# A change to a kernel

A Trainium2 kernel in Tile for eight cores. Each change is traced through the code before it is run; then its result is given, and at the end why.

## The inputs

From the reference program:

~~~python
D_MODEL = 2048
BATCH = 1
SEQ = 512
DEPTH = 1
CHUNK = 64
N_META = 16
PAD_LEAD = CHUNK - N_META
EPS = 1e-6
SSD_HEADS = 32
SSD_HEAD_DIM = 64
D_SSD = SSD_HEADS * SSD_HEAD_DIM
SSD_GROUPS = 8
SSD_HEADS_PER_GROUP = SSD_HEADS // SSD_GROUPS
D_STATE = 128
CONV_WIDTH = 4
D_CONV = D_SSD + 2 * SSD_GROUPS * D_STATE
ATT_Q_HEADS = 16
ATT_KV_HEADS = 4
ATT_REP = ATT_Q_HEADS // ATT_KV_HEADS
ATT_HEAD_DIM = 64
D_ATT = ATT_Q_HEADS * ATT_HEAD_DIM
D_KV = ATT_KV_HEADS * ATT_HEAD_DIM
WINDOW = 128
WINDOW_CHUNKS = WINDOW // CHUNK
BAND = (WINDOW_CHUNKS + 1) * CHUNK
ROPE_THETA = 10000.0
D_MIX = D_SSD + D_ATT
D_IN_PROJ = D_SSD + D_CONV + SSD_HEADS + D_ATT + 2 * D_KV + D_ATT
kernel_name = "hymba_ssd_swa_sink_streaming_layer"
_drawn_inputs = setup_float32
def setup_float32(seed: int = 0) -> dict:
    key = jax.random.key(0)
    ks = jax.random.split(key, 14)
    f32 = jnp.float32
    x = jax.random.normal(ks[0], (BATCH, SEQ, D_MODEL), f32)
    meta_tokens = jax.random.normal(ks[1], (N_META, D_MODEL), f32)
    norm_pre_w = 1.0 + 0.01 * jax.random.normal(ks[2], (DEPTH, D_MODEL), f32)
    w_in = jax.random.normal(ks[3], (DEPTH, D_MODEL, D_IN_PROJ), f32) * D_MODEL ** -0.5
    conv_w = jax.random.normal(ks[4], (DEPTH, CONV_WIDTH, D_CONV), f32) * CONV_WIDTH ** -0.5
    conv_b = 0.02 * jax.random.normal(ks[5], (DEPTH, D_CONV), f32)
    dt0 = jnp.exp(jax.random.uniform(ks[6], (DEPTH, SSD_HEADS), f32,
                                     minval=math.log(1e-3), maxval=math.log(1e-1)))
    dt_bias = dt0 + jnp.log(-jnp.expm1(-dt0))
    a_log = jnp.log(jax.random.uniform(ks[7], (DEPTH, SSD_HEADS), f32, minval=1.0, maxval=16.0))
    d_skip = 1.0 + 0.01 * jax.random.normal(ks[8], (DEPTH, SSD_HEADS), f32)
    ssd_norm_w = 1.0 + 0.01 * jax.random.normal(ks[9], (DEPTH, D_SSD), f32)
    attn_sinks = 0.5 * jax.random.normal(ks[10], (DEPTH, ATT_Q_HEADS), f32)
    w_out = jax.random.normal(ks[11], (DEPTH, D_MIX, D_MODEL), f32) * D_MIX ** -0.5
    norm_post_w = 1.0 + 0.01 * jax.random.normal(ks[12], (DEPTH, D_MODEL), f32)
    return {"x": x, "meta_tokens": meta_tokens, "norm_pre_w": norm_pre_w, "w_in": w_in,
            "conv_w": conv_w, "conv_b": conv_b, "dt_bias": dt_bias, "a_log": a_log,
            "d_skip": d_skip, "ssd_norm_w": ssd_norm_w, "attn_sinks": attn_sinks,
            "w_out": w_out, "norm_post_w": norm_post_w}
def setup_float32(seed=0):
    import zlib
    import numpy as np
    out = dict(_drawn_inputs(seed))
    spreads = {}
    factors = {'norm_pre_w': 5.152,
     'd_skip': 64.0,
     'ssd_norm_w': 63.424,
     'attn_sinks': 8.0,
     'norm_post_w': 46.9,
     'conv_b': 8.0}
    for name, (base, spread) in spreads.items():
        noise = np.random.default_rng([zlib.crc32(name.encode()), seed]).standard_normal(out[name].shape)
        drawn = base * np.exp(spread * noise) if base else spread * noise
        out[name] = __import__('jax').numpy.asarray(drawn.astype(out[name].dtype))
    for name, factor in factors.items():
        out[name] = (out[name] * factor).astype(out[name].dtype)
    return out
def setup_inputs():
    return {k: jnp.asarray(v).astype(jnp.bfloat16) for k, v in setup_float32(0).items()}
~~~

## The kernel

This version passes the check below. Lines that stand in the diff are not repeated here, as marked.

~~~python
import ml_dtypes
import numpy as np
import concourse.bass as bass
from concourse import mybir
F32 = mybir.dt.float32
BF = mybir.dt.bfloat16
ACTF = mybir.ActivationFunctionType
ALU = mybir.AluOpType
AX = mybir.AxisListType
EPS = 1e-6
NK = 16
NT = 4
META = 16
SEQ = 512
TOK = SEQ + META
C_Z, C_XS, C_B, C_C, C_DT, C_Q, C_K, C_V, C_G = 0, 2048, 4096, 5120, 6144, 6176, 7200, 7456, 7712
def input_shard_spec():
    eight = ("core_a", "core_b", "hbm")
    return {
        "dt_bias": (None, eight),
        "a_log": (None, eight),
        "d_skip": (None, eight),
        "attn_sinks": (None, eight),
        "ssd_norm_w": (None, eight),
    }
def _constants():
    p = np.arange(128)
    ident = np.eye(128)
    triu = (p[:, None] <= p[None, :]).astype(np.float64)
    strict = (p[:, None] > p[None, :]).astype(np.float64)
    key = np.arange(256)[None, :]
    late = (p >= 64)[:, None]
    bad0 = ((key >= 16) & (key < 128)) | (~late & (key >= 192))
    bad = (~late & (key >= 192)) | (late & (key < 64))
    mask0, mask = np.where(bad0, -30000.0, 0.0), np.where(bad, -30000.0, 0.0)
# ... lines 36 to 45 stand in the diff
    for t in range(NT):
        pos[:, t] = META + 128 * t + p
# ... lines 48 to 113 stand in the diff
    for lo, n, col in ((C_B - 2048, 128, 0), (C_C - 2048, 128, 128), (0, 256, 256)):
        G.dma_start(out=rows[0:4, col:col + n], in_=cvw[:, bass.ds(lo + pidg * n, n)])
        G.dma_start(out=rows[4:5, col:col + n], in_=cvb[:, bass.ds(lo + pidg * n, n)])
    G.dma_start(out=rows[5:6, 256:512], in_=ins["ssd_norm_w"][:, :])
    small = sb.tile([128, 16], BF, name="small")
    G.dma_start(out=small[:, 0:4], in_=ins["dt_bias"][:, :].partition_broadcast(128))
# ... lines 120 to 143 stand in the diff
    G.memset(onesb[:], 1.0)
    kt = sb.tile([128, 128 + SEQ], BF, name="kt")
    G.memset(kt[:, 0:128], 0.0)
    qt = [sb.tile([128, SEQ], BF, name=f"qt{h}") for h in range(2)]
    G.memset(qt[0][64:128, :], 0.0)
    G.memset(qt[1][0:64, :], 0.0)
# ... lines 150 to 156 stand in the diff
    def bank(tag, shape, dt=F32):
        return ps.tile(shape, dt, name=tag, tag=tag, bufs={"tp": 2, "acc": 3, "s": 3}[tag])
    nw = sb.tile([128, 16], F32, name="nw")
    pw = sb.tile([128, 4, 6], F32, name="pw")
    hnT = sb.tile([128, NK, TOK], BF, name="hnT")
# ... lines 162 to 169 stand in the diff
        V.tensor_copy(nw[:], p[:])
    def setup_params():
        p = bank("tp", [128, 4, 6], BF)
# ... lines 173 to 178 stand in the diff
        col = 128 * t
        for half in range(2):
            p = bank("tp", [128, 8, 128], BF)
            for j in range(8):
                k = 8 * half + j
                T.transpose(p[:, j, 0:n], src[:, 128 * k:128 * k + 128], ident[0:n, 0:n])
# ... lines 185 to 191 stand in the diff
    rec = [sb.tile([128, 2048], BF, name=f"rec{t}") for t in range(NT)]
    junk, junk2 = rec[2], rec[3]
    scrap = sb.tile([128, 512], BF, name="scrap")
    def sumsq(t):
        n = 128 if t < NT else META
        src = xt[t] if t < NT else xm
        if t % 2 == 0:
            act(junk[0:n, :], src[:], ACTF.Square, accum_out=ss[0:n, t:t + 1])
# ... lines 200 to 236 stand in the diff
    dAhf = sb.tile([128, 5, 4], F32, name="dAhf")
    dAlf = sb.tile([128, 5, 4], F32, name="dAlf")
    ecd = sb.tile([128, 2, 5, 4], F32, name="ecd")
    negsink = sb.tile([128, 2], F32, name="negsink")
    sink = sb.tile([128, 2], F32, name="sink")
    dsk = sb.tile([128, 2, 128], BF, name="dsk")
    rbc = sb.tile([128, TOK], F32, name="rbc")
    def dt_batch():
        tmp = [sb.tile([128, 5, 4], F32, name=f"dtt{i}") for i in range(4)]
        aneg = sb.tile([128, 4], F32, name="aneg")
        act(aneg[:], small[:, 4:8], ACTF.Exp)
        bc = lambda ap: ap.unsqueeze(1).broadcast_to([128, 5, 4])
        V.tensor_tensor(tmp[0][:], dtr[:], bc(small[:, 0:4]), ALU.add)
        V.scalar_tensor_tensor(tmp[1][:], tmp[0][:], -1.0, tmp[0][:], ALU.mult, ALU.max)
        act(tmp[2][:], tmp[1][:], ACTF.Exp, scale=-1.0)
        act(tmp[3][:], tmp[2][:], ACTF.Ln, bias=1.0)
        V.scalar_tensor_tensor(dt[:], tmp[0][:], 0.0, tmp[3][:], ALU.max, ALU.add)
        dA = sb.tile([128, 5, 4], F32, name="dA")
        V.scalar_tensor_tensor(dA[:], dt[:], -1.0, bc(aneg[:]), ALU.mult, ALU.mult)
        V.tensor_copy(dAh[:], dA[:])
        V.tensor_tensor(dAl[:], dA[:], dAh[:], ALU.subtract)
        V.tensor_copy(dAhf[:], dAh[:])
        V.tensor_copy(dAlf[:], dAl[:])
        V.tensor_copy(sink[:], small[:, 12:14])
        V.tensor_scalar(negsink[:], small[:, 12:14], -1.0, None, ALU.mult)
        for a in range(2):
            V.tensor_tensor(
                dsk[:, a, :].rearrange("p (r c) -> p r c", r=2),
                ident[:].rearrange("p (r c) -> p r c", r=2),
                small[:, 8 + 2 * a:10 + 2 * a].unsqueeze(2).broadcast_to([128, 2, 64]),
                ALU.mult,
            )
    def cums():
        p = bank("s", [128, 2, 5, 4])
        fl = lambda a: a.rearrange("p t r -> p (t r)")
        for i, m in enumerate((triu, onesb[:])):
            T.matmul(p[:, i].rearrange("p t r -> p (t r)"), m, fl(dAh[:]), start=True, stop=False)
            T.matmul(p[:, i].rearrange("p t r -> p (t r)"), m, fl(dAl[:]), start=False, stop=True)
        act(ecd[:], p[:], ACTF.Exp)
    def rstd_bc():
        p = bank("s", [128, SEQ])
        pm = bank("s", [128, META])
        for t in range(5):
            n = 128 if t < NT else META
            d = wk.tile([128, 128], F32, name="diag")
            V.tensor_scalar(d[0:n, 0:n], ident[0:n, 0:n], rstd[0:n, t:t + 1], None, ALU.mult)
            dst = p[:, 128 * t:128 * t + 128] if t < NT else pm[:]
            T.matmul(dst, ones[0:n, :], d[0:n, 0:n], start=True, stop=True)
        V.tensor_copy(rbc[:, 0:SEQ], p[:])
        V.tensor_copy(rbc[:, SEQ:TOK], pm[:])
    xb = [sb.tile([128, TOK], BF, name=f"xb{c}") for c in range(4)]
    def project_x(c):
        p = bank("acc", [128, SEQ])
        pm = bank("s", [128, META])
        for k in range(NK):
            w = wx[:, k, 128 * c:128 * c + 128]
            T.matmul(p[:], w, hnT[:, k, 0:SEQ], start=k == 0, stop=k == NK - 1)
            T.matmul(pm[:], w, hnT[:, k, SEQ:TOK], start=k == 0, stop=k == NK - 1)
            if k % 4 == 3 and k != NK - 1:
                yield
        V.tensor_tensor(u[c][:, 3:19], pm[:], rbc[:, SEQ:TOK], ALU.mult)
        V.tensor_tensor(u[c][:, 19:3 + TOK], p[:], rbc[:, 0:SEQ], ALU.mult)
        v = wk.tile([128, TOK], F32, name="cv")
        act(v[:], u[c][:, 0:TOK], ACTF.Identity, scale=pw[:, c, 0:1], bias=pw[:, c, 4:5])
# ... lines 301 to 312 stand in the diff
        p = bank("tp", [128, 2, 128], BF)
        if t < NT:
            T.transpose(p[:, 0, :], qkb[t][:, 0:128], ident[:])
        T.transpose(p[:, 1, 0:n], qkb[t][0:n, 128:256], ident[0:n, 0:n])
        if t < NT:
            c = slice(128 * t, 128 * t + 128)
            S.copy(qt[0][0:64, c], p[0:64, 0, :])
            S.copy(qt[1][64:128, c], p[64:128, 0, :])
            V.tensor_copy(kt[:, 128 + 128 * t:256 + 128 * t], p[:, 1, :])
        else:
            V.tensor_copy(kt[:, 0:n], p[:, 1, 0:n])
    def att2(t):
        p = bank("s", [128, 2, 256])
        m = mask0 if t == 0 else mask
        for h in range(2):
            T.matmul(p[:, h, :], qt[h][:, 128 * t:128 * t + 128], kt[:, 128 * t:128 * t + 256], start=True, stop=False)
            T.matmul(p[:, h, :], ident[:], m, start=False, stop=True)
        mx = wk.tile([128, 2], F32, name="mx")
        V.tensor_reduce(mx[:], p[:], AX.X, ALU.max)
        nm = wk.tile([128, 2], F32, name="nm")
        V.scalar_tensor_tensor(nm[:], mx[:], -0.125, negsink[:], ALU.mult, ALU.min)
        pe = wk.tile([128, 2, 256], BF, name="pe")
        rs = wk.tile([128, 2], F32, name="rs")
        for h in range(2):
            act(pe[:, h, :], p[:, h, :], ACTF.Exp, scale=0.125, bias=nm[:, h:h + 1], accum_out=rs[:, h:h + 1])
        es = wk.tile([128, 2], F32, name="es")
        V.tensor_tensor(es[:], sink[:], nm[:], ALU.add)
        act(es[:], es[:], ACTF.Exp)
        V.tensor_tensor(rs[:], rs[:], es[:], ALU.add)
        rd = wk.tile([128, 2], F32, name="rd", bufs=4)
        V.reciprocal(rd[:], rs[:])
        st["att", t] = pe, rd
    def att3(t):
        pe, rd = st["att", t]
        p = bank("tp", [128, 4, 128], BF)
        for h in range(2):
            for i in range(2):
                T.transpose(p[:, 2 * h + i, :], pe[:, h, 128 * i:128 * i + 128], ident[:])
        pt = wk.tile([128, 4, 128], BF, name="pt")
        S.copy(pt[:], p[:])
        st["pt", t] = pt
    def att4(t):
        _, rd = st["att", t]
        pt = st["pt", t]
        p = bank("s", [128, 2, 64])
        for h in range(2):
# ... lines 359 to 377 stand in the diff
    def seg(t):
# ... lines 379 to 385 stand in the diff
        act(E[t][:], p[:], ACTF.Exp)
    bx = lambda ap, n=128: ap.unsqueeze(2).broadcast_to([n, 4, 64])
    def ssd_meta():
        n = META
        rh = wk.tile([128, 2, 4], BF, name="mrh")
        p = bank("s", [128, 4])
        T.matmul(p[0:n, :], strict[0:n, 0:n], dAh[0:n, 4, :], start=True, stop=False)
        T.matmul(p[0:n, :], strict[0:n, 0:n], dAl[0:n, 4, :], start=False, stop=True)
        de = wk.tile([128, 4], F32, name="mde")
        act(de[0:n, :], p[0:n, :], ACTF.Exp)
        V.tensor_tensor(de[0:n, :], de[0:n, :], dt[0:n, 4, :], ALU.mult)
        q = bank("tp", [128, 3, 128], BF)
        for i, c in enumerate((2, 3, 0)):
            T.transpose(q[0:n, i, :], xb[c][:, 0:n], ident[:])
        xd = wk.tile([128, 256], BF, name="mxd")
        V.tensor_tensor(xd[0:n, :].rearrange("p (r c) -> p r c", r=4), q[0:n, 0:2, :].rearrange("p a (r c) -> p (a r) c", r=2), bx(de[0:n, :], n), ALU.mult)
        bt = wk.tile([128, 128], BF, name="mbt")
        V.tensor_copy(bt[0:n, :], q[0:n, 2, :])
        p2 = bank("s", [128, 256])
        T.matmul(p2[:], bt[0:n, :], xd[0:n, :], start=True, stop=True)
        V.tensor_copy(hst[0][:].rearrange("p r c -> p (r c)"), p2[:])
        S.copy(hsb[0][:], p2[:])
    def ssd1(t):
        lo = META + 128 * t
        q = bank("tp", [128, 3, 128], BF)
        for i, c in enumerate((2, 3, 0)):
            T.transpose(q[:, i, :], xb[c][:, lo:lo + 128], ident[:])
        xd = wk.tile([128, 256], BF, name="xd")
        V.tensor_tensor(xd[:].rearrange("p (r c) -> p r c", r=4), q[:, 0:2, :].rearrange("p a (r c) -> p (a r) c", r=2), bx(dt[:, t, :]), ALU.mult)
        bt = wk.tile([128, 128], BF, name="bt")
        S.copy(bt[:], q[:, 2, :])
        xe = wk.tile([128, 256], BF, name="xe")
        V.tensor_tensor(xe[:].rearrange("p (r c) -> p r c", r=4), xd[:].rearrange("p (r c) -> p r c", r=4), E[t][:, :, 127:128].broadcast_to([128, 4, 64]), ALU.mult)
        p = bank("s", [128, 128])
        T.matmul(p[:], xb[0][:, lo:lo + 128], xb[1][:, lo:lo + 128], start=True, stop=True)
        cb = wk.tile([128, 128], BF, name="cb")
        V.tensor_tensor(cb[:], p[:], triu, ALU.mult)
        M = wk.tile([128, 4, 128], BF, name="M")
        V.tensor_tensor(M[:], E[t][:], cb[:].unsqueeze(1).broadcast_to([128, 4, 128]), ALU.mult)
        st["ssd", t] = xd, bt, xe, M
    def ssd2(t):
        lo = META + 128 * t
        xd, bt, xe, M = st["ssd", t]
        p = bank("s", [128, 2, 256])
        for a in range(2):
            T.matmul(p[:, 0, 128 * a:128 * a + 128], xb[2 + a][:, lo:lo + 128], dsk[:, a, :], start=True, stop=False, skip_group_check=True)
            for r in (2 * a, 2 * a + 1):
                T.matmul(p[:, 0, 64 * r:64 * r + 64], M[:, r, :], xd[:, 64 * r:64 * r + 64], start=False, stop=True, skip_group_check=True)
        T.matmul(p[:, 1, :], xb[1][:, lo:lo + 128], hsb[t][:], start=True, stop=True, skip_group_check=True)
        if t < NT - 1:
            p2 = bank("s", [128, 256])
            T.matmul(p2[:], bt[:], xe[:], start=True, stop=True)
            G.tensor_tensor(hst[t + 1][:], hst[t][:], bx(ecd[:, 1, t, :]), ALU.mult)
            V.tensor_tensor(hst[t + 1][:], hst[t + 1][:], p2[:].rearrange("p (r c) -> p r c", r=4), ALU.add)
            V.tensor_copy(hsb[t + 1][:], hst[t + 1][:].rearrange("p r c -> p (r c)"))
        y = wk.tile([128, 256], F32, name="y")
# ... lines 442 to 459 stand in the diff
        for i in range(2):
            V.tensor_scalar(mixT[t][:, i, :], q[:, i, :], pw[:, 2 + i, 5:6], None, ALU.mult)
        S.copy(mixT[t][:, 2, :], q[:, 2, :])
    fin = [sb.tile([128, 256], BF, name=f"fin{t}") for t in range(NT)]
    gat = xt
    same = sb.tile([128, 128], F32, name="same")
    def out_proj(t, cc):
        part = wk.tile([128, 2048], BF, name="part")
        for c in range(4):
            p = bank("acc", [128, 512])
            for k in range(3):
                T.matmul(p[:], mixT[t][:, k, :], wo[:, k, 512 * c:512 * c + 512], start=k == 0, stop=k == 2)
            dst = part[:, 512 * c:512 * c + 512]
            if c % 2 == 0:
                S.copy(dst, p[:])
            else:
                V.tensor_copy(dst, p[:])
        inc = cc.remote_dma_broadcast_einops(rec[t][:], part[:], remote_sem=cc.sems[t], rearrange="R (S j) c -> S (R j) c")
        cc.wait_inc(cc.sems[t], 16, acquire=[rec[t][:]])
    def finish(t, cc):
        p = bank("s", [128, 256])
        for g in range(8):
            T.matmul(p[:], sel[:, g, :], rec[t][:, 256 * g:256 * g + 256], start=g == 0, stop=g == 7)
        s2 = wk.tile([128, 2], F32, name="s2")
# ... lines 484 to 553 stand in the diff
            finish(3, cc)
~~~

## The check

Each version is built for the chip and then run in the instruction-level simulator with its race detector on. The run must end, and the outputs must be finite and agree with the reference within bounds. A version can fail by a data race, a semaphore race, a deadlock, NaN or inf, wrong values, a read of memory that it has not written, or a refusal by the build. The simulator fills memory that was never written with NaN and refuses most reads of bytes that still belong to an earlier tile. Tile gives a tile its slot at its first write; tiles of one tag take their slots in the order in which the code first writes them, while other ready work may be reordered; a deadlock over slots is found when the kernel is built. The race detector takes semaphore waits and drains, with what follows from them, as order. Queue order serves between TensorE's matmuls and transposes, except in the row-tile case below; on another engine it does not order a compute instruction's write after an earlier compute instruction's read, whatever the distance. It also counts as data races, when nothing orders them, two engines on one PSUM bank and 32-partition quadrant, reads included; two matmuls from different row tiles of one tiling mode into one bank and quadrant; and two Pool instructions in which different Q7 cores both read or both write the same 16 partitions, the cores being counted from each operand's start partition. A wait on an engine's compute instruction covers its earlier compute instructions. Most reads of SBUF or PSUM bytes last written under another tensor's name are refused, padding included.

## Change 1, to the kernel above

~~~diff
--- before.py
+++ after.py
@@ -36,10 +36,12 @@
     sel = np.zeros((128, 8, 128))
     for g in range(8):
         for q in range(128):
-            sel[q, g, g * 16 + q % 16] = 1.0
-    same = (p[:, None] % 16 == p[None, :] % 16).astype(np.float64)
-    early = np.concatenate([ident], 1)
-    late_c = np.concatenate([triu, strict, mask0, mask, sel.reshape(128, -1), same], 1)
+            sel[q, g, (q % 16) * 8 + g] = 1.0
+    same = (p[:, None] // 8 == p[None, :] // 8).astype(np.float64)
+    pick = np.zeros((128, 128))
+    pick[:8] = p[None, :] % 8 == np.arange(8)[:, None]
+    one = np.concatenate([triu, strict, mask0, mask], 1)
+    two = np.concatenate([sel.reshape(128, -1), same, pick], 1)
     half = 32
     inv = 10000.0 ** (-np.arange(half) / half)
     pos = np.zeros((128, 5))
@@ -48,66 +50,79 @@
     pos[:, 4] = p
     ang = pos[:, :, None] * inv[None, None, :]
     cos, sin = np.cos(ang), np.sin(ang)
-    rope = np.concatenate([cos, cos, -sin, sin], 2)
-    return (
-        early.astype(ml_dtypes.bfloat16),
-        late_c.astype(ml_dtypes.bfloat16),
-        rope.reshape(128, -1).astype(np.float32),
-    )
+    rope = np.concatenate([cos, -sin, sin], 2)
+    b = ml_dtypes.bfloat16
+    return ident.astype(b), one.astype(b), two.astype(b), rope.reshape(128, -1).astype(np.float32)
 def kernel(tc, ins, outs):
     nc = tc.nc
     out = outs[0]
-    early_np, late_np, rope_np = _constants()
-    d_early = nc.inline_tensor(early_np, name="k_early")
-    d_late = nc.inline_tensor(late_np, name="k_late")
-    d_rope = nc.inline_tensor(rope_np, name="k_rope")
+    consts = [nc.inline_tensor(a, name=f"k_const{i}") for i, a in enumerate(_constants())]
     with (
         tc.sbuf_pool(name="sb", bufs=1) as sb,
         tc.sbuf_pool(name="wk", bufs=2) as wk,
         tc.psum_pool(name="ps", bufs=1) as ps,
     ):
-        _body(tc, nc, ins, out, d_early, d_late, d_rope, sb, wk, ps)
-def _body(tc, nc, ins, out, d_early, d_late, d_rope, sb, wk, ps):
+        _body(tc, nc, ins, out, consts, sb, wk, ps)
+def _body(tc, nc, ins, out, consts, sb, wk, ps):
+    d_ident, d_one, d_two, d_rope = consts
     V, S, G, T = nc.vector, nc.scalar, nc.gpsimd, nc.tensor
     act = S.activation
-    S.preload_act_table_set("natural_log_exp_and_others")
+    S.preload_act_table_set("exp_and_others")
     x = ins["x"][0]
     w_in = ins["w_in"][0].rearrange("(k p) c -> p k c", p=128)
     w_out = ins["w_out"][0]
+    load = nc.sync.dma_start
     ident = sb.tile([128, 128], BF, name="ident")
-    S.dma_start(out=ident[:], in_=d_early[:, :])
+    S.dma_start(out=ident[:], in_=d_ident[:, :])
     nw_rows = sb.tile([16, 128], BF, name="nw_rows")
     S.dma_start(out=nw_rows[:], in_=ins["norm_pre_w"][0].rearrange("(k p) -> k p", p=128))
-    xt = []
-    for t in range(NT):
-        one = sb.tile([128, 2048], BF, name=f"x{t}")
-        S.dma_start(out=one[:], in_=x[128 * t:128 * t + 128, :])
-        xt.append(one)
+    xt = [sb.tile([128, 2048], BF, name=f"x{t}") for t in range(NT)]
     xm = sb.tile([META, 2048], BF, name="xm")
-    S.dma_start(out=xm[:], in_=ins["meta_tokens"][:, :])
+    def load_x(t):
+        load(out=xt[t][:], in_=x[128 * t:128 * t + 128, :])
+    wz = sb.tile([128, NK, 256], BF, name="wz")
+    wx = sb.tile([128, NK, 512], BF, name="wx")
+    wdt = sb.tile([128, NK, 4], BF, name="wdt")
+    wq = sb.tile([128, NK, 384], BF, name="wq")
+    wo = sb.tile([128, 3, 2048], BF, name="wo")
+    xres = sb.tile([128, NT, 256], BF, name="xres")
+    one = sb.tile([128, 768], BF, name="one")
+    two = sb.tile([128, 1280], BF, name="two")
+    rope = sb.tile([128, 5, 96], F32, name="rope")
+    load_x(0)
     pid = nc.sync.partition_id()
     pidg = nc.gpsimd.partition_id()
-    wq = sb.tile([128, NK, 260], BF, name="wq")
-    for h in range(2):
-        ks = slice(8 * h, 8 * h + 8)
-        nc.sync.dma_start(out=wq[:, ks, 0:128], in_=w_in[:, ks, bass.ds(C_Q + pid * 128, 128)])
-        nc.sync.dma_start(out=wq[:, ks, 128:192], in_=w_in[:, ks, bass.ds(C_K + (pid // 2) * 64, 64)])
-        nc.sync.dma_start(out=wq[:, ks, 192:256], in_=w_in[:, ks, bass.ds(C_V + (pid // 2) * 64, 64)])
-        nc.sync.dma_start(out=wq[:, ks, 256:260], in_=w_in[:, ks, bass.ds(C_DT + pid * 4, 4)])
-    wx = sb.tile([128, NK, 512], BF, name="wx")
-    nc.sync.dma_start(out=wx[:, :, 0:128], in_=w_in[:, :, bass.ds(C_B + pid * 128, 128)])
-    nc.sync.dma_start(out=wx[:, :, 128:256], in_=w_in[:, :, bass.ds(C_C + pid * 128, 128)])
-    nc.sync.dma_start(out=wx[:, :, 256:512], in_=w_in[:, :, bass.ds(C_XS + pid * 256, 256)])
-    wz = sb.tile([128, NK, 384], BF, name="wz")
-    nc.sync.dma_start(out=wz[:, :, 0:256], in_=w_in[:, :, bass.ds(C_Z + pid * 256, 256)])
-    nc.sync.dma_start(out=wz[:, :, 256:384], in_=w_in[:, :, bass.ds(C_G + pid * 128, 128)])
-    wo = sb.tile([128, 3, 2048], BF, name="wo")
-    nc.sync.dma_start(out=wo[:, 0:2, :], in_=w_out[bass.ds(pid * 256, 256), :].rearrange("(k p) c -> p k c", p=128))
-    nc.sync.dma_start(out=wo[:, 2, :], in_=w_out[bass.ds(2048 + pid * 128, 128), :])
-    xres = sb.tile([128, NT, 256], BF, name="xres")
-    for t in range(NT):
-        for g in range(8):
-            pass
+    def load_w(dst, col, n, unit, who=None):
+        who = pid if who is None else who
+        load(out=dst, in_=w_in[:, unit, bass.ds(col + who * n, n)])
+    ha, hb, al = slice(0, 8), slice(8, 16), slice(0, 16)
+    load_w(wz[:, ha, :], C_Z, 256, ha)
+    load_x(1)
+    load_w(wz[:, hb, :], C_Z, 256, hb)
+    load_x(2)
+    load_x(3)
+    load(out=xm[:], in_=ins["meta_tokens"][:, :])
+    load_w(wx[:, ha, 256:512], C_XS, 256, ha)
+    load_w(wx[:, hb, 256:512], C_XS, 256, hb)
+    load_w(wdt[:], C_DT, 4, al)
+    load(out=one[:], in_=d_one[:, :])
+    load_w(wx[:, :, 0:128], C_B, 128, al)
+    load_w(wx[:, :, 128:256], C_C, 128, al)
+    load_w(wq[:, :, 256:320], C_K, 64, al, pid // 2)
+    load_w(wq[:, :, 320:384], C_V, 64, al, pid // 2)
+    load_w(wq[:, :, 0:128], C_Q, 128, al)
+    load(out=rope[:], in_=d_rope[:, :].rearrange("p (t c) -> p t c", t=5))
+    load_w(wq[:, :, 128:256], C_G, 128, al)
+    load(out=wo[:, 0:2, :], in_=w_out[bass.ds(pid * 256, 256), :].rearrange("(k p) c -> p k c", p=128))
+    load(out=wo[:, 2, :], in_=w_out[bass.ds(2048 + pid * 128, 128), :])
+    load(out=two[:], in_=d_two[:, :])
+    load(
+        out=xres[:],
+        in_=x.rearrange("(t r j) (g c) -> r (j g) t c", t=NT, r=8, g=8)[bass.ds(pid, 1)].rearrange("r p t c -> (r p) t c"),
+    )
+    triu, strict = one[:, 0:128], one[:, 128:256]
+    mask0, mask = one[:, 256:512], one[:, 512:768]
+    sel = two[:, 0:1024].rearrange("p (g c) -> p g c", g=8)
     rows = sb.tile([6, 512], BF, name="rows")
     G.memset(rows[:], 0.0)
     cvw, cvb = ins["conv_w"][0], ins["conv_b"]
@@ -120,24 +135,15 @@
     G.dma_start(out=small[:, 4:8], in_=ins["a_log"][:, :].partition_broadcast(128))
     G.dma_start(out=small[:, 8:12], in_=ins["d_skip"][:, :].partition_broadcast(128))
     G.dma_start(out=small[:, 12:14], in_=ins["attn_sinks"][:, :].partition_broadcast(128))
-    late = sb.tile([128, 128 * 15], BF, name="late")
-    G.dma_start(out=late[:], in_=d_late[:, :])
-    triu, strict = late[:, 0:128], late[:, 128:256]
-    mask0, mask = late[:, 256:512], late[:, 512:768]
-    sel = late[:, 768:1792].rearrange("p (g c) -> p g c", g=8)
-    same_bf = late[:, 1792:1920]
-    rope = sb.tile([128, 5, 128], F32, name="rope")
-    G.dma_start(out=rope[:], in_=d_rope[:, :].rearrange("p (t c) -> p t c", t=5))
-    wpost = sb.tile([128, 256], BF, name="wpost")
-    npw = ins["norm_post_w"][0].rearrange("(g c) -> g c", g=8)
-    for g in range(8):
-        G.dma_start(out=wpost[16 * g:16 * g + 16, :], in_=npw[g:g + 1, :].partition_broadcast(16))
-        G.dma_start(
-            out=xres[16 * g:16 * g + 16, :, :],
-            in_=x[:, 256 * g:256 * g + 256].rearrange("(t r j) c -> r j t c", t=NT, r=8)[bass.ds(pidg, 1)].rearrange("r j t c -> (r j) t c"),
-        )
-    eps = sb.tile([128, 1], F32, name="eps")
-    G.memset(eps[:], EPS)
+    wp_rows = sb.tile([8, 256], BF, name="wp_rows")
+    G.dma_start(out=wp_rows[:], in_=ins["norm_post_w"][0].rearrange("(g c) -> g c", g=8))
+    wpost = sb.tile([128, 256], F32, name="wpost")
+    mhalf = sb.tile([128, 8], F32, name="mhalf")
+    G.memset(mhalf[:], -0.5)
+    def rsqrt(dst, src, scale):
+        n, m = src.shape
+        V.tensor_scalar(dst, src, scale, EPS, ALU.mult, ALU.add)
+        G.tensor_tensor(dst, dst, mhalf[0:n, 0:m], ALU.pow)
     ones = sb.tile([128, 128], F32, name="ones")
     G.memset(ones[:], 1.0)
     onesb = sb.tile([128, 128], BF, name="onesb")
@@ -150,7 +156,6 @@
     vt = sb.tile([128, 5, 64], BF, name="vt")
     G.memset(vt[:, 0, :], 0.0)
     dtr = sb.tile([128, 5, 4], F32, name="dtr")
-    G.memset(dtr[:], 0.0)
     u = [sb.tile([128, 3 + TOK], F32, name=f"u{c}") for c in range(4)]
     for c in range(4):
         G.memset(u[c][:, 0:3], 0.0)
@@ -162,8 +167,9 @@
     ss = sb.tile([128, 5], F32, name="ss")
     rstd = sb.tile([128, 5], F32, name="rstd")
     hr = sb.tile([128, 5], F32, name="hr")
-    lnt = sb.tile([128, 5], F32, name="lnt")
     G.memset(ss[:], 1.0)
+    G.memset(rstd[:], 1.0)
+    G.memset(hr[:], 1.0)
     def setup_nw():
         p = bank("tp", [128, 16], BF)
         T.transpose(p[:], nw_rows[:], ident[0:16, 0:16])
@@ -173,6 +179,7 @@
         for c in range(4):
             T.transpose(p[:, c, :], rows[:, 128 * c:128 * c + 128], ident[0:6, 0:6])
         V.tensor_copy(pw[:], p[:])
+        V.tensor_scalar(pw[:, :, 0:5], p[:, :, 0:5], 0.5, None, ALU.mult)
     def transpose_x(t):
         n = 128 if t < NT else META
         src = xt[t] if t < NT else xm
@@ -185,7 +192,7 @@
             for j in range(8):
                 k = 8 * half + j
                 dst = hnT[:, k, col:col + n]
-                if j % 5 in (0, 2, 4):
+                if j % 2 == 0:
                     act(dst, p[:, j, 0:n], ACTF.Copy, scale=nw[:, k:k + 1])
                 else:
                     V.tensor_scalar(dst, p[:, j, 0:n], nw[:, k:k + 1], None, ALU.mult)
@@ -200,37 +207,56 @@
         else:
             V.scalar_tensor_tensor(junk2[0:n, :], src[:], 1.0, src[:], ALU.mult, ALU.mult, accum_out=ss[0:n, t:t + 1])
         c = slice(t, t + 1)
-        act(lnt[0:n, c], ss[0:n, c], ACTF.Ln, scale=1.0 / 2048, bias=eps[0:n, :])
-        act(rstd[0:n, c], lnt[0:n, c], ACTF.Exp, scale=-0.5)
-    qkb = {}
+        rsqrt(rstd[0:n, c], ss[0:n, c], 1.0 / 2048)
+        V.tensor_scalar(hr[0:n, c], rstd[0:n, c], 0.5, None, ALU.mult)
+    qkb, gate = {}, {}
+    mix = [sb.tile([128, 3, 128], BF, name=f"mix{t}") for t in range(NT)]
     def project_q(t):
         n = 128 if t < NT else META
-        lo = 0 if t < NT else 128
-        p = bank("acc", [128, 260])
+        lo = 0 if t < NT else 256
+        p = bank("acc", [128, 384])
         for k in range(NK):
-            T.matmul(p[0:n, lo:260], hnT[:, k, 128 * t:128 * t + n], wq[:, k, lo:260], start=k == 0, stop=k == NK - 1)
-        s = wk.tile([128, 260], F32, name="qs")
-        act(s[0:n, lo:260], p[0:n, lo:260], ACTF.Copy, scale=rstd[0:n, t:t + 1])
+            T.matmul(p[0:n, lo:384], hnT[:, k, 128 * t:128 * t + n], wq[:, k, lo:384], start=k == 0, stop=k == NK - 1)
+            if t < NT and k in (5, 10):
+                yield
         slot = t + 1 if t < NT else 0
-        G.tensor_copy(vt[0:n, slot, :], s[0:n, 192:256])
-        G.tensor_copy(dtr[0:n, t, :], s[0:n, 256:260])
+        s = wk.tile([128, 3, 64], F32, name="qs")
+        act(s[0:n, 2, :], p[0:n, 256:320], ACTF.Copy, scale=rstd[0:n, t:t + 1])
+        if t < NT:
+            act(s[0:n, 0:2, :].rearrange("p a c -> p (a c)"), p[0:n, 0:128], ACTF.Copy, scale=rstd[0:n, t:t + 1])
+        V.tensor_scalar(vt[0:n, slot, :], p[0:n, 320:384], rstd[0:n, t:t + 1], None, ALU.mult)
         h0 = 0 if t < NT else 2
-        q3 = s[0:n, 0:192].rearrange("p (h e d) -> p h e d", h=3, e=2)[:, h0:3]
         nh = 3 - h0
+        q3 = s[0:n].rearrange("p h (e d) -> p h e d", e=2)[:, h0:3]
         a = wk.tile([128, 3, 2, 32], F32, name="ra")
         b = wk.tile([128, 3, 2, 32], F32, name="rb")
-        r = rope[0:n, t, :].rearrange("p (f d) -> p f d", f=4)
+        r = rope[0:n, t, :].rearrange("p (f d) -> p f d", f=3)
         bc = lambda ap: ap.unsqueeze(1).broadcast_to([n, nh, 32])
         for e in range(2):
             G.tensor_tensor(a[0:n, h0:3, e, :], q3[:, :, e, :], bc(r[:, 0, :]), ALU.mult)
-            G.tensor_tensor(b[0:n, h0:3, e, :], q3[:, :, 1 - e, :], bc(r[:, 2 + e, :]), ALU.mult)
-        o = wk.tile([128, 256], BF, name="qkb", bufs=5)
-        if t < NT:
-            V.tensor_tensor(o[0:n, 0:192], a[0:n].rearrange("p h e d -> p (h e d)"), b[0:n].rearrange("p h e d -> p (h e d)"), ALU.add)
-        else:
-            V.tensor_tensor(o[0:n, 128:192], a[0:n, 2].rearrange("p e d -> p (e d)"), b[0:n, 2].rearrange("p e d -> p (e d)"), ALU.add)
+            G.tensor_tensor(b[0:n, h0:3, e, :], q3[:, :, 1 - e, :], bc(r[:, 1 + e, :]), ALU.mult)
+        o = wk.tile([128, 256], BF, name="qkb", bufs=3)
+        fl = lambda w: w[0:n].rearrange("p h e d -> p (h e d)")[:, 64 * h0:192]
+        V.tensor_tensor(o[0:n, 64 * h0:192], fl(a), fl(b), ALU.add)
         V.tensor_copy(o[0:n, 192:256], o[0:n, 128:192])
         qkb[t] = o
+        if t < NT:
+            th = wk.tile([128, 128], F32, name="gth")
+            act(th[:], p[:, 128:256], ACTF.Tanh, scale=hr[:, t:t + 1])
+            gs = wk.tile([128, 128], F32, name="ggs")
+            act(gs[:], p[:, 128:256], ACTF.Copy, scale=hr[:, t:t + 1])
+            gt = wk.tile([128, 128], F32, name="ggt", bufs=3)
+            V.scalar_tensor_tensor(gt[:], th[:], 1.0, gs[:], ALU.add, ALU.mult)
+            gate[t] = gt
+        yield
+    def project_dt():
+        p = bank("s", [128, 5, 4])
+        V.memset(p[:, 4, :], 0.0)
+        for t in range(5):
+            n = 128 if t < NT else META
+            for k in range(NK):
+                T.matmul(p[0:n, t, :], hnT[:, k, 128 * t:128 * t + n], wdt[:, k, :], start=k == 0, stop=k == NK - 1, skip_group_check=True)
+        V.tensor_tensor(dtr[:], p[:], rstd[:].unsqueeze(2).broadcast_to([128, 5, 4]), ALU.mult)
     dt = sb.tile([128, 5, 4], F32, name="dt")
     dAh = sb.tile([128, 5, 4], BF, name="dAh")
     dAl = sb.tile([128, 5, 4], BF, name="dAl")
@@ -301,12 +327,9 @@
         for i in range(1, 4):
             V.scalar_tensor_tensor(v[:], u[c][:, i:i + TOK], pw[:, c, i:i + 1], v[:], ALU.mult, ALU.add)
         e = wk.tile([128, TOK], F32, name="ce", bufs=1)
-        act(e[:], v[:], ACTF.Exp, scale=-1.0)
-        V.tensor_scalar(e[:], e[:], 1.0, None, ALU.add)
-        V.reciprocal(e[:], e[:])
-        V.tensor_tensor(xb[c][:], v[:], e[:], ALU.mult)
+        act(e[:], v[:], ACTF.Tanh)
+        V.scalar_tensor_tensor(xb[c][:], e[:], 1.0, v[:], ALU.add, ALU.mult)
         yield
-    att = sb.tile([128, NT, 128], F32, name="att")
     st = {}
     def att1(t):
         n = 128 if t < NT else META
@@ -359,19 +382,17 @@
             for i in range(2):
                 T.matmul(p[:, h, :], pt[:, 2 * h + i, :], vt[:, t + i, :], start=i == 0, stop=i == 1)
         for h in range(2):
-            V.tensor_scalar(att[:, t, 64 * h:64 * h + 64], p[:, h, :], rd[:, h:h + 1], None, ALU.mult)
-    zg = sb.tile([128, NT, 384], F32, name="zg")
+            V.scalar_tensor_tensor(mix[t][:, 2, 64 * h:64 * h + 64], p[:, h, :], rd[:, h:h + 1], gate[t][:, 64 * h:64 * h + 64], ALU.mult, ALU.mult)
+    zg = sb.tile([128, NT, 256], F32, name="zg")
     def project_z(t):
-        p = bank("acc", [128, 384])
+        p = bank("acc", [128, 256])
         for k in range(NK):
             T.matmul(p[:], hnT[:, k, 128 * t:128 * t + 128], wz[:, k, :], start=k == 0, stop=k == NK - 1)
-        s = wk.tile([128, 384], F32, name="zs")
-        act(s[:], p[:], ACTF.Copy, scale=rstd[:, t:t + 1])
-        e = wk.tile([128, 384], F32, name="ze")
-        act(e[:], s[:], ACTF.Exp, scale=-1.0)
-        V.tensor_scalar(e[:], e[:], 1.0, None, ALU.add)
-        V.reciprocal(e[:], e[:])
-        V.tensor_tensor(zg[:, t, :], s[:], e[:], ALU.mult)
+        zs = wk.tile([128, 256], F32, name="zs")
+        act(zs[:], p[:], ACTF.Copy, scale=hr[:, t:t + 1])
+        th = wk.tile([128, 256], F32, name="zth")
+        act(th[:], p[:], ACTF.Tanh, scale=hr[:, t:t + 1])
+        V.scalar_tensor_tensor(zg[:, t, :], th[:], 1.0, zs[:], ALU.add, ALU.mult)
     E = [sb.tile([128, 4, 128], BF, name=f"E{t}") for t in range(NT)]
     hst = [sb.tile([128, 4, 64], F32, name=f"h{t}") for t in range(NT)]
     hsb = [sb.tile([128, 256], BF, name=f"hb{t}") for t in range(NT)]
@@ -379,7 +400,7 @@
         rh = [wk.tile([128, 4, 128], BF, name=f"seg{i}") for i in range(2)]
         for i, d in enumerate((dAhf, dAlf)):
             for r in range(4):
-                V.tensor_scalar(rh[i][:, r, :], triu, d[:, t, r:r + 1], None, ALU.mult)
+                G.tensor_scalar(rh[i][:, r, :], triu, d[:, t, r:r + 1], None, ALU.mult)
         p = bank("s", [128, 4, 128])
         for i in range(2):
             T.matmul(p[:].rearrange("p r l -> p (r l)"), strict, rh[i][:].rearrange("p r l -> p (r l)"), start=i == 0, stop=i == 1)
@@ -442,18 +463,14 @@
         y4 = y[:].rearrange("p (r c) -> p r c", r=4)
         V.tensor_tensor(y4, p[:, 1, :].rearrange("p (r c) -> p r c", r=4), bx(ecd[:, 0, t, :]), ALU.mult)
         V.tensor_tensor(y[:], y[:], p[:, 0, :], ALU.add)
-        V.tensor_tensor(y[:], y[:], zg[:, t, 0:256], ALU.mult)
+        V.tensor_tensor(y[:], y[:], zg[:, t, :], ALU.mult)
         s1 = wk.tile([128, 2], F32, name="s1")
         act(scrap[:, 0:256], y[:], ACTF.Square, accum_out=s1[:, 0:1])
-        act(s1[:, 1:2], s1[:, 0:1], ACTF.Ln, scale=1.0 / 256, bias=eps[:])
-        act(s1[:, 1:2], s1[:, 1:2], ACTF.Exp, scale=-0.5)
-        mx = wk.tile([128, 3, 128], BF, name="mix")
-        V.tensor_scalar(mx[:, 0:2, :].rearrange("p a c -> p (a c)"), y[:], s1[:, 1:2], None, ALU.mult)
-        V.tensor_tensor(mx[:, 2, :], att[:, t, :], zg[:, t, 256:384], ALU.mult)
-        st["mix", t] = mx
+        rsqrt(s1[:, 1:2], s1[:, 0:1], 1.0 / 256)
+        V.tensor_scalar(mix[t][:, 0:2, :].rearrange("p a c -> p (a c)"), y[:], s1[:, 1:2], None, ALU.mult)
     mixT = [sb.tile([128, 3, 128], BF, name=f"mixT{t}") for t in range(NT)]
     def ssd3(t):
-        mx = st["mix", t]
+        mx = mix[t]
         q = bank("tp", [128, 3, 128], BF)
         for i in range(3):
             T.transpose(q[:, i, :], mx[:, i, :], ident[:])
@@ -484,70 +501,75 @@
         act(scrap[:, 256:512], p[:], ACTF.Square, accum_out=s2[:, 0:1])
         p1 = bank("s", [128, 1])
         T.matmul(p1[:], same[:], s2[:, 0:1], start=True, stop=True)
-        act(s2[:, 1:2], p1[:], ACTF.Ln, scale=1.0 / 2048, bias=eps[:])
-        act(s2[:, 1:2], s2[:, 1:2], ACTF.Exp, scale=-0.5)
+        rsqrt(s2[:, 1:2], p1[:], 1.0 / 2048)
         o = wk.tile([128, 256], F32, name="o")
         V.scalar_tensor_tensor(o[:], p[:], s2[:, 1:2], wpost[:], ALU.mult, ALU.mult)
         V.tensor_tensor(fin[t][:], o[:], xres[:, t, :], ALU.add)
-        cc.remote_dma_broadcast_einops(gat[t][:], fin[t][:], remote_sem=cc.sems[4 + t], repeat="R (g j) c -> S (R j) (g c)", sizes={"g": 8})
+        cc.remote_dma_broadcast_einops(gat[t][:], fin[t][:], remote_sem=cc.sems[4 + t], repeat="R (j g) c -> S (R j) (g c)", sizes={"g": 8})
         cc.wait_inc(cc.sems[4 + t], 16, acquire=[gat[t][:]])
         nc.sync.dma_start(out=out[0, 128 * t:128 * t + 128, :], in_=gat[t][:])
+    def setup_post():
+        p = bank("s", [128, 256])
+        T.matmul(p[:], two[0:8, 1152:1280], wp_rows[:], start=True, stop=True)
+        S.copy(wpost[:], p[:])
+        V.tensor_copy(same[:], two[:, 1024:1152])
+    def weave(gen, pieces):
+        for _ in gen:
+            if pieces:
+                for f in pieces.pop(0):
+                    f()
+    def P(f, *a):
+        return lambda: f(*a)
     with tc.manual_schedule(engines={mybir.EngineType.PE}):
         setup_nw()
-        for t in range(5):
-            sumsq(t)
         transpose_x(0)
+        sumsq(0)
         transpose_x(1)
-        project_q(0)
+        sumsq(1)
+        project_z(0)
         transpose_x(2)
-        project_q(1)
+        sumsq(2)
+        project_z(1)
         transpose_x(3)
-        project_q(2)
+        sumsq(3)
+        project_z(2)
         transpose_x(4)
-        project_q(3)
-        project_q(4)
+        sumsq(4)
+        project_z(3)
         setup_params()
-        V.tensor_copy(same[:], same_bf)
-        dt_batch()
         rstd_bc()
         with tc.collective(
             replica_groups=[list(range(8))],
             shared_outs=[r[:] for r in rec] + [g[:] for g in gat],
             sems=8,
         ) as cc:
-            pieces = [
-                lambda: att1(4), lambda: (att1(0), cums()), lambda: (att1(1), att2(0)), lambda: (seg(0), att1(2)),
-                lambda: (att2(1), att3(0)), lambda: att1(3), lambda: (att4(0), att2(2)), lambda: (att3(1), seg(1)),
-                lambda: (att2(3), att4(1)), lambda: att3(2), lambda: seg(2), lambda: (att3(3), att4(2)),
-                lambda: seg(3), lambda: att4(3),
-            ]
-            for c in range(4):
-                for _ in project_x(c):
-                    if pieces:
-                        pieces.pop(0)()
-            while pieces:
-                pieces.pop(0)()
-            project_z(0)
-            ssd_meta()
-            ssd1(0)
-            project_z(1)
-            ssd2(0)
-            ssd1(1)
-            project_z(2)
+            weave(project_x(2), [])
+            weave(project_x(3), [[P(project_dt)], [P(dt_batch)]])
+            weave(project_x(0), [[], [P(cums)], [P(seg, 0)], [P(seg, 1)]])
+            weave(project_x(1), [[], [P(seg, 2)], [P(seg, 3)]])
+            weave(project_q(4), [])
+            weave(project_q(0), [[], [P(att1, 4)], [P(ssd_meta)]])
+            weave(project_q(1), [[P(ssd1, 0)], [P(att1, 0)], [P(att2, 0)]])
+            weave(project_q(2), [[P(ssd2, 0), P(ssd1, 1)], [P(att1, 1), P(att3, 0)], [P(att2, 1), P(att4, 0)]])
             ssd2(1)
             ssd3(0)
             ssd1(2)
-            project_z(3)
+            weave(project_q(3), [[P(att1, 2), P(att3, 1)], [P(att2, 2), P(ssd2, 2)], [P(att4, 1), P(ssd1, 3)]])
             out_proj(0, cc)
+            att1(3)
+            att3(2)
             ssd3(1)
-            ssd2(2)
-            ssd1(3)
+            ssd2(3)
+            att2(3)
             out_proj(1, cc)
+            att4(2)
+            att3(3)
             ssd3(2)
-            ssd2(3)
+            setup_post()
             out_proj(2, cc)
+            att4(3)
+            ssd3(3)
             finish(0, cc)
-            ssd3(3)
             out_proj(3, cc)
             finish(1, cc)
             finish(2, cc)
~~~

### Trace

1. The hunks, in order.
 - Constants: `sel` and `same` are renumbered, `pick` is new, tables become `one` (768) and `two` (1280), rope has 96 columns.
 - Loads: sync-queue loads into `wz`, `wx`, `wdt`, `wq`, `one`, `two`, `xres`.
 - Pool setup: `wp_rows`, `mhalf`, a `rsqrt` helper; memsets of `dtr` and `eps` go.
 - `rstd`, `hr` memsets; `pw` halved in columns 0:5.
 - `project_q` becomes a generator with the gate; `project_dt` is new, tag "s".
 - Silu by Tanh in `project_x` and `project_z`; `att4` writes `mix[t]`; `seg` moves to Pool.
 - `finish`, `setup_post` and the schedule with `weave`.

2. Do widths match? 128+128+256+256=768; 1024+128+128=1280. `sel` is two[:,0:1024], `same` 1024:1152, `pick` 1152:1280. Rope is 3·32=96 per token block, with `r[:, 0, :]` cos and `1 + e` giving -sin, sin. All agree with their slices.

3. Does the new row order hold end to end? `rec` partition q is R·16+j. `sel[q, g, (q % 16) * 8 + g]` sends it to row 8j+g, summing over R. `same` joins rows of equal m//8, one token. `pick` gives row m norm weight row m%8=g. `xres` uses (j g): j steps 2048 elements, g steps 256, and 8·256=2048, so the pair is one stride of 256, count 128. The return is "(j g) c -> (R j) (g c)": row 8j+g goes to row 16R+j, columns 256g. For core 3, j=5, g=2: row 42 to row 53, column 512. Consistent.

4. Could that return DMA step partitions in a later dim? The Trainium skill warns that an SBUF-side pattern takes partitions from dim 0 only. The source in order (j g) is 128 consecutive rows, one partition dim; the destination has j alone as partition. A legal form exists; how the helper splits it is not printed.

5. Rsqrt. V writes `dst` as src·scale+EPS from SBUF or, in `finish`, one PSUM input, which VectorE may read. Pool then does `G.tensor_tensor(dst, dst, mhalf[0:n, 0:m], ALU.pow)`, all SBUF, shapes [n,1], starts at partition 0. Both are tracked by Tile, so V→G→V is waited. x^(-0.5) equals the old Ln/Exp pair. The Trainium skill does not say whether Pool takes pow in this form; that stays an open risk.

6. Are rows 16:128 of column 4 defined? `rstd` is memset to 1.0 and `hr` too. `project_dt` reads all `p[:]`; `V.memset(p[:, 4, :], 0.0)` covers rows 16:128 of t=4 and matmuls overwrite rows 0:16. t=0..3 write all 128 rows. `dtr` is thus wholly written by V, so the removed memset is not missed.

7. Do the start flags in `project_dt` damage data? Groups close in turn: t=0 k=0..15, then t=1. Each start clears bits over the bank, not data, as the Trainium skill's PSUM page states, and no earlier group is resumed. Columns of t=4 get start on k=0 and accumulate at k=1..15. No open group is broken.

8. `project_q` for t=4: lo=256, h0=2. `s[0:16,2,:]`, a/b `[:,2]`, o 128:192 and its copy 192:256 are written; `att1(4)` reads qkb 128:256 of 16 rows. `fl` slices 128:192. For t<4 columns 0:128 Q, 128:256 G, 256:320 K, 320:384 V match the loads. vt slot 0 gets the memset, then 16 rows from V.

9. Silu: with h=s/2, (tanh h+1)·h equals s·sigmoid(s). Conv halves weights and bias in `pw` 0:5, leaving column 5 for the SSD norm weight. The overlapping V writes of `pw` are ordered by Tile. Conv input `u` still uses full `rbc`. Values agree.

10. Activation tables: preload is now `exp_and_others`, which lists exp and tanh; `dt_batch` still uses Ln. The Trainium skill says a load is normally placed before any activation that needs one. This costs time, not values, if it holds here too.

11. Run the weave. `project_x` yields at k=3,7,11 and the end; x(3) gives `project_dt`, `dt_batch`; x(0) gives cums, seg 0, seg 1; x(1) seg 2, seg 3. cums follows `dt_batch`: dAh exists. `project_q(t)` for t<4 yields after k=5, k=10 and the end. q(0): att1(4), ssd_meta, both after q(4) and all xb. q(1): ssd1(0), att1(0), att2(0). q(2): ssd2(0), ssd1(1), att1(1), att3(0), att2(1), att4(0), with gate[0] present. q(3): att1(2), att3(1), att2(2), ssd2(2), att4(1), ssd1(3); ssd2(1) wrote hsb[2] before. The tail: att1(3), att3(2), ssd2(3), att2(3), att4(2), att3(3), att4(3). kt 384:640 for att2(3) comes from att1(2), att1(3). mix[1] is complete before ssd3(1), mix[3] before ssd3(3).

12. Could slots deadlock? qkb, 3 slots: order 4,0,1,2,3; 2 takes 4's slot after att1(4), 3 takes 0's after att1(0). gate, 3: gate[3] takes gate[0]'s, released by att4(0) in q(2). pe, 2: att2(2) follows att3(0), att2(3) follows att3(1). pt, 2: att3(2) follows att4(0), att3(3) follows att4(1). xd, bt, xe, M, 2 each: ssd1(2) follows ssd2(0), ssd1(3) follows ssd2(1).

13. PSUM tags: "s" 3, "tp" 2, "acc" 3, eight banks. `project_x` holds one s (pm) and one acc; each piece inside holds at most one more s. `ssd2` in q(2) holds p and p2; q holds only acc. `finish` holds p and p1. `rstd_bc` two. Each is read by engines needing no later PE instruction.

14. `seg` on Pool: `triu` and `rh` in SBUF, fp32 pointer scalar, all start partition 0, so each core keeps its own partitions. PE reads them through Tile waits. Legal by memory.

15. `setup_post`: K=8 rows, M=128, N=256 into a bank of its own; `same` is cast to F32 before `finish(0)`. `wpost` and `same` are written before their first read. `gat = xt`: all transposes and `sumsq` precede the collective, as do uses of rec[2], rec[3]. Sems and the 16 counts are unchanged.

16. Weighing: no failure is found in data flow, slots or row order. The riskiest new access is the reordered remote return and the Pool pow; step 3's row sums close the first for values, while operator legality rests on unseen builder behaviour. The forecast is a pass, with a build refusal the next likeliest.

Verdict before the run: it passes the check (chance of passing: 75 in 100).

### Result

The version passed the check.

## Why change 1 passed

A near version read memory that it had not written, or went out of bounds:

~~~text
concourse.bass_interp.WorkerFailure: Worker process crashed during simulation: 1 (exit code 1), 2 (exit code 1), 3 (exit code 1), 4 (exit code 1), 5 (exit code 1), 6 (exit code 1), 7 (exit code 1), 8 (exit code 1)
Worker 1 raised RuntimeError: Attempt to read data for sbuf tensor rstd_192 (id: 42) accessed memory that's partially uninitialized
(The other workers' errors are in this exception's `raised`, and on stderr.)
~~~

From that version to this one:

~~~diff
--- before.py
+++ after.py
@@ -169,4 +169,6 @@
     hr = sb.tile([128, 5], F32, name="hr")
     G.memset(ss[:], 1.0)
+    G.memset(rstd[:], 1.0)
+    G.memset(hr[:], 1.0)
     def setup_nw():
         p = bank("tp", [128, 16], BF)
~~~

The likeliest place to break is the new full-tile read in `project_dt`: `V.tensor_tensor(dtr[:], p[:], rstd[:].unsqueeze(2).broadcast_to([128, 5, 4]), ALU.mult)`. It reads `rstd` on 128 partitions in all five columns. `rsqrt(rstd[0:n, c], ss[0:n, c], 1.0 / 2048)` writes 128 rows for t=0..3 but, with n = META = 16, only rows 0:16 of column 4. Rows 16:128 of that column get bytes only from `G.memset(rstd[:], 1.0)`.

The near version lacks that line, and its message names the tile: "sbuf tensor rstd_192 ... partially uninitialized". The message does not name the reading instruction, but only `project_dt` reads column 4 past row 15: the other reads of it, in `sumsq` with its `rsqrt`, in `rstd_bc` and in `project_q`, take `0:n`. The rule, that unwritten memory may as a rule not be read, comes from the check and the message.

The PSUM operand of the same instruction has the same gap, closed by `V.memset(p[:, 4, :], 0.0)`. In the kernel before the change, `project_q` scaled by `rstd[0:n, t:t + 1]` and `dtr` itself was memset, so no full-height read of `rstd` met the gap.

The `hr` memset came along with it, but every printed read of `hr` is in columns 0 to 3, written on 128 rows. Whether dropping only that memset would fail is not run.

On a chip. No chip run of this version is shown, and a pass in the simulator leaves that open.

The trace in hindsight. Step 6 decided it: it names rows 16:128 of column 4 and the memsets that fill them, the very line the near version lacked. The last step, though, ranks "the reordered remote return and the Pool pow" as riskiest instead. Step 7's "clears bits over the bank, not data" is sound, and its groups do close in turn.

Step 13's "each piece inside holds at most one more s" holds on a recount for `project_dt`, `cums` and `seg`. Its last sentence, "Each is read by engines needing no later PE instruction", is false for `finish`: the last read of `p` takes `s2[:, 1:2]`, which needs the later matmul into `p1`. This does no harm, since `p1` has a slot of its own among the three of tag "s".

The pass settles, for build and simulator, the doubts of steps 4 and 5 over the remote return and Pool `pow`. Step 4 rested on the unprinted helper.

To carry over. When a per-block product of `0:n` rows becomes one full-tile instruction, check that every operand, in SBUF and PSUM, has its short block's remaining partitions written first.
